# A change to a kernel

A Trainium2 kernel in Tile. Each change is traced through the code before it is run; then its result is given, and at the end why.

## The inputs

From the reference program:

~~~python
D_MODEL = 1024
BATCH = 1
SEQ = 2048
DEPTH = 1
HG_HEADS = 8
HG_DK = 128
HG_DV = D_MODEL // HG_HEADS
HG_CHUNK = 64
RET_HEADS = 8
RET_DV = D_MODEL // RET_HEADS
RET_DK = RET_DV // 2
RET_CHUNK = 128
ROPE_BASE = 10000.0
EPS = 1e-6
HG_Q = HG_HEADS * HG_DK
HG_V = HG_HEADS * HG_DV
RET_Q = RET_HEADS * RET_DK
RET_V = RET_HEADS * RET_DV
SPLITS = [HG_Q, HG_Q, HG_V, HG_V, RET_Q, RET_Q, RET_V, RET_V, D_MODEL, D_MODEL]
D_IN = sum(SPLITS)
kernel_name = "hybrid_hgrn2_retention_gated_block"
_drawn_inputs = setup_inputs
def setup_inputs(seed: int = 0) -> dict:
    key = jax.random.key(seed)
    ks = jax.random.split(key, 12)
    f32 = jnp.float32
    x = jax.random.normal(ks[0], (BATCH, SEQ, D_MODEL), f32)
    c = jax.random.normal(ks[1], (BATCH, D_MODEL), f32)
    norm_g = 1.0 + 0.05 * jax.random.normal(ks[2], (DEPTH, D_MODEL), f32)
    w_ada = 0.5 * D_MODEL ** -0.5 * jax.random.normal(ks[3], (DEPTH, D_MODEL, 3 * D_MODEL), f32)
    b_ada = 0.02 * jax.random.normal(ks[4], (DEPTH, 3 * D_MODEL), f32)
    w_in = D_MODEL ** -0.5 * jax.random.normal(ks[5], (DEPTH, D_MODEL, D_IN), f32)
    hg_lb_logits = 0.5 * jax.random.normal(ks[6], (DEPTH + 1, HG_Q), f32)
    hg_norm_g = 1.0 + 0.05 * jax.random.normal(ks[7], (DEPTH, HG_V), f32)
    ret_norm_g = 1.0 + 0.05 * jax.random.normal(ks[8], (DEPTH, RET_V), f32)
    w_out = D_MODEL ** -0.5 * jax.random.normal(ks[9], (DEPTH, D_MODEL, D_MODEL), f32)
    final_g = 1.0 + 0.05 * jax.random.normal(ks[10], (D_MODEL,), f32)
    return {"x": x, "c": c, "norm_g": norm_g, "w_ada": w_ada, "b_ada": b_ada,
            "w_in": w_in, "hg_lb_logits": hg_lb_logits, "hg_norm_g": hg_norm_g,
            "ret_norm_g": ret_norm_g, "w_out": w_out, "final_g": final_g}
def setup_inputs(seed=0):
    import zlib
    import numpy as np
    out = dict(_drawn_inputs(seed))
    spreads = {}
    factors = {'norm_g': 4.096, 'b_ada': 3.833, 'hg_lb_logits': 8.0, 'hg_norm_g': 8.0, 'ret_norm_g': 8.0}
    for name, (base, spread) in spreads.items():
        noise = np.random.default_rng([zlib.crc32(name.encode()), seed]).standard_normal(out[name].shape)
        drawn = base * np.exp(spread * noise) if base else spread * noise
        out[name] = __import__('jax').numpy.asarray(drawn.astype(out[name].dtype))
    for name, factor in factors.items():
        out[name] = (out[name] * factor).astype(out[name].dtype)
    return out
~~~

## The kernel

This version passes the check below. Parts that the changes do not touch are left out, as marked.

~~~python
from contextlib import ExitStack, contextmanager
from itertools import chain
import concourse.bass as bass
import concourse.tile as tile
from concourse import mybir
from concourse.masks import make_identity
from concourse._compat import with_exitstack
F32 = mybir.dt.float32
F32R = mybir.dt.float32r
I32 = mybir.dt.int32
U8 = mybir.dt.uint8
AF = mybir.ActivationFunctionType
# ... lines 13 to 16 left out
EPS = 1e-6
D = 1024
L = 2048
P = 128
KT = D // P
H = 8
NP = H // 2
SB = 1024
NSB = L // SB
BLK = 512
NBLK = SB // BLK
CH = SB // P
NQP = 3
# ... lines 30 to 33 left out
GAP = 9.0
NPD = 3
@with_exitstack
def tile_hybrid(ctx: ExitStack, tc: tile.TileContext, a: dict, out: bass.AP):
    nc = tc.nc
    V, S, G = nc.vector, nc.scalar, nc.gpsimd
    class InOrder:
        def __init__(self):
            self.on = False
        def matmul(self, **kw):
            made = nc.tensor.matmul(**kw)
            return tc.keep_in_program_order(made) if self.on else made
        def transpose(self, **kw):
            made = nc.tensor.transpose(**kw)
            return tc.keep_in_program_order(made) if self.on else made
    PE = InOrder()
    cpool = ctx.enter_context(tc.tile_pool(name="cpool", bufs=1))
    hpool = ctx.enter_context(tc.tile_pool(name="hpool", bufs=1))
    wpool = ctx.enter_context(tc.tile_pool(name="wpool", bufs=1))
    upool = ctx.enter_context(tc.tile_pool(name="upool", bufs=1))
    dpool = ctx.enter_context(tc.tile_pool(name="dpool", bufs=1, space=DRAM))
# ... lines 55 to 61 stand in the diff
        t = cpool.tile(shape, dt, name=name, tag=name)
        nc.sync.dma_start(out=t, in_=src)
        return t
    lates = []
    def const_(name, shape, src, dt=F32):
        t = cpool.tile(shape, dt, name=name, tag=name)
        lates.append((t, src))
        return t
    def late_consts():
        m32 = upool.tile([P, 512], I32, name="m32", tag="sg", bufs=3)
        nc.sync.dma_start(out=m32[:, 0:66], in_=a["msk"])
        G.tensor_copy(
            out=msk, in_=m32[:, 0:64].rearrange("p (l t) -> p l t", l=4).unsqueeze(2).broadcast_to([P, 4, 16, 16])
        )
        G.tensor_copy(out=dmsk, in_=m32[:, 64:66].unsqueeze(1).broadcast_to([P, 16, 2]))
        for t, src in lates:
            nc.sync.dma_start(out=t, in_=src)
    ident = cpool.tile([P, P], F32, name="ident", tag="ident")
    make_identity(nc, ident)
    mhalf = cpool.tile([P, 1], F32, name="mhalf", tag="mhalf")
    V.memset(mhalf, -0.5)
    ones = cpool.tile([P, P], F32, name="ones", tag="ones")
    V.memset(ones, 1.0)
    cT = const("cT", [P, KT], a["c_t"])
    lg = const("lg", [P, 2 * H], a["lb_t"])
    def rstd_of(dst, ss, width, n, eps=None):
        if eps is None:
            G.tensor_scalar(out=ss, in0=ss, scalar1=1.0 / n, scalar2=EPS, op0=ALU.mult, op1=ALU.add)
        else:
            V.scalar_tensor_tensor(out=ss, in0=ss, scalar=1.0 / n, in1=eps, op0=ALU.mult, op1=ALU.add)
        G.tensor_tensor(out=dst, in0=ss, in1=mhalf.broadcast_to([P, width]), op=ALU.pow)
    lbt = cpool.tile([P, 4 * H], F32, name="lbt", tag="lbt")
    lb = cpool.tile([P, H], F32, name="lb", tag="lb")
    omlb = cpool.tile([P, H], F32, name="omlb", tag="omlb")
    V.tensor_tensor(out=lbt[:, 0:H], in0=lg[:, 0:H], in1=lg[:, H : 2 * H], op=ALU.max)
    V.tensor_tensor(out=lbt[:, H : 2 * H], in0=lg[:, 0:H], in1=lbt[:, 0:H], op=ALU.subtract)
    V.tensor_tensor(out=lbt[:, 2 * H : 3 * H], in0=lg[:, H : 2 * H], in1=lbt[:, 0:H], op=ALU.subtract)
    S.activation(out=lbt[:, H : 3 * H], in_=lbt[:, H : 3 * H], func=AF.Exp)
    V.tensor_tensor(out=lbt[:, 3 * H : 4 * H], in0=lbt[:, H : 2 * H], in1=lbt[:, 2 * H : 3 * H], op=ALU.add)
    V.reciprocal(lbt[:, 3 * H : 4 * H], lbt[:, 3 * H : 4 * H])
    V.tensor_tensor(out=lb, in0=lbt[:, H : 2 * H], in1=lbt[:, 3 * H : 4 * H], op=ALU.mult)
    V.tensor_scalar(out=omlb, in0=lb, scalar1=-1.0, scalar2=1.0, op0=ALU.mult, op1=ALU.add)
    sc = cpool.tile([P, KT], F32, name="sc", tag="sc")
    S.activation(out=sc, in_=cT, func=AF.Sigmoid)
    V.tensor_tensor(out=sc, in0=sc, in1=cT, op=ALU.mult)
    ng = const("ng", [P, KT], a["ng_t"])
    bad = const("bad", [P, 2 * KT], a["bada_t"])
    V.tensor_scalar(out=bad[:, KT : 2 * KT], in0=bad[:, KT : 2 * KT], scalar1=1.0, scalar2=None, op0=ALU.add)
# ... lines 110 to 115 left out
    def ada_row_of_c():
        scb = hpool.tile([P, D], F32, name="scb", tag="h1", bufs=8)
        dgs = upool.tile([P, 2049], F32, name="dgs", tag="k", bufs=1)
        for i in range(2):
            dg = dgs[:, i * 512 : (i + 1) * 512]
            for k4 in range(4):
                kt = 4 * i + k4
                V.tensor_scalar(
                    out=dg[:, k4 * P : (k4 + 1) * P], in0=ident, scalar1=sc[:, kt : kt + 1], scalar2=None, op0=ALU.mult
                )
            ps = dense_ps(f"scp{i}")
            PE.matmul(out=ps, lhsT=ones, rhs=dg, start=True, stop=True)
            V.tensor_copy(out=scb[:, i * 512 : (i + 1) * 512], in_=ps)
        return scb
    def ada(kt, scb):
        m = cpool.tile([P, 2], F32, name=f"modp{kt}", tag=f"modp{kt}")
        for i in range(2):
            w = was[kt, i]
            V.tensor_tensor_reduce(
                out=w, in0=w, in1=scb, scale=1.0, scalar=bad[:, i * KT + kt : i * KT + kt + 1], op0=ALU.mult, op1=ALU.add,
                accum_out=m[:, i : i + 1],
            )
        V.tensor_tensor(out=m[:, 1:2], in0=m[:, 1:2], in1=ng[:, kt : kt + 1], op=ALU.mult)
        modp[kt], amul[kt] = m[:, 0:1], m[:, 1:2]
    def ada_row(j):
        acc = upool.tile([P, 512], F32, name=f"acc{j}", tag="qk", bufs=2)
        bg_ = upool.tile([P, 512], F32, name=f"gate{j}", tag="tr", bufs=3)
        nc.sync.dma_start(out=bg_, in_=a["bgate"][:, j * 512 : (j + 1) * 512].broadcast_to([P, 512]))
        for k2 in range(KT // 2):
            w = wpool.tile([P, 2, 512], F32, name=f"wg{j}_{k2}", tag="raw", bufs=NRAW)
            nc.sync.dma_start(out=w, in_=a["w_gate"][j, 2 * k2 : 2 * k2 + 2].rearrange("k p n -> p k n"))
            for i in range(2):
                kt = 2 * k2 + i
                if kt == 0:
                    V.tensor_scalar(out=acc, in0=w[:, i, :], scalar1=sc[:, 0:1], scalar2=None, op0=ALU.mult)
                else:
                    V.scalar_tensor_tensor(
# ... lines 153 to 159 stand in the diff
    gate = {}
    msk = cpool.tile([P, 4, 16, 16], U8, name="msk", tag="msk")
    dmsk = cpool.tile([P, 16, 2], U8, name="dmsk", tag="dmsk")
    epsx = const_("epsx", [P, H], a["epsx"])
    zeta = const_("zeta", [P, H], a["zeta"])
    gC = const_("gC", [P, NP], a["gC"])
    af = cpool.tile([P, 16, P], F32, name="af", tag="af")
# ... lines 167 to 182 stand in the diff
    class Background:
        def __init__(self):
            self.lanes = []
            self.side = []
            self.late = []
            self.since = 0.0
            self.beat = 0.0
            self.bursts = 0
            self.now = 0.0
            self.posts = []
            self.hold = None
        def burst(self):
            if self.hold is None:
# ... lines 196 to 198 left out
        def one_burst(self):
            self.bursts += 1
            done, now = False, list(self.lanes)
            while now:
                again = []
                for g in now:
                    try:
                        said = next(g)
                    except StopIteration:
                        self.lanes.remove(g)
# ... lines 209 to 211 left out
                    if said == "mid":
                        again.append(g)
                now = again
# ... lines 215 to 220 left out
        def post(self, wait, fn):
            self.posts.append((self.now + wait, fn))
        def deliver(self, all_=False):
            for x in list(self.posts):
                if all_ or x[0] <= self.now:
# ... lines 226 to 236 left out
        def tick(self, w):
            self.since += w
            self.beat += w
            self.now += w
# ... lines 241 to 244 left out
            if self.since >= GAP:
                if self.burst():
                    self.since = 0.0
        def force(self):
            self.since = 0.0
# ... lines 250 to 255 left out
    bg = Background()
    held = {}
    def take(tag, cap):
        while held.get(tag, 0) >= cap:
            if not bg.force():
                raise RuntimeError(f"no {tag} is freed")
        held[tag] = held.get(tag, 0) + 1
# ... lines 263 to 265 left out
    def load_x(t, nm):
        halves = []
        for i in range(2):
            xt = upool.tile([P, 512], F32, name=f"{nm}{t}_{i}", tag="v", bufs=NV)
            nc.sync.dma_start(out=xt, in_=a["x"][t * P : (t + 1) * P, i * 512 : (i + 1) * 512])
            halves.append(xt)
# ... lines 272 to 275 left out
    def x_rstd(t, xt, nm):
        sq = upool.tile([P, 512], F32, name=f"sq{nm}", tag="sg", bufs=3)
        ss = upool.tile([P, 2], F32, name=f"xss{nm}", tag="ss", bufs=4)
        for i in range(2):
            S.activation(out=sq, in_=xt[i], func=AF.Square, accum_out=ss[:, i : i + 1])
        r = upool.tile([P, 2], F32, name=f"xr{nm}", tag="rr", bufs=4)
        V.tensor_tensor(out=r[:, 0:1], in0=ss[:, 0:1], in1=ss[:, 1:2], op=ALU.add)
# ... lines 283 to 287 left out
    def split_h(b, kt, pre):
        hi, lo = pair_h(f"h{b}_{kt}", b % 2)
        h32 = upool.tile([P, 512], F32, name=f"h32_{b}_{kt}", tag="sg", bufs=3)
        S.activation(out=h32, in_=pre, func=AF.Identity, scale=amul[kt], bias=modp[kt])
        if b == 0:
            S.activation(out=hi, in_=h32, func=AF.Copy)
        else:
            V.tensor_copy(out=hi, in_=h32)
        last = V.tensor_tensor(out=lo, in0=h32, in1=hi, op=ALU.subtract)
        hts[b, kt] = (hi, lo)
        return last
    def first_x(t, xt, r):
        for i in range(2):
            if t < 4:
                last = S.activation(out=xt[i], in_=xt[i], func=AF.Copy, scale=r)
            else:
                last = V.tensor_scalar(out=xt[i], in0=xt[i], scalar1=r, scalar2=None, op0=ALU.mult)
        return last
# ... lines 306 to 312 stand in the diff
                )
            pss.append(ps)
        return pss
    rbs = {}
    def block_r(b):
        rb = upool.tile([P, 512], F32, name=f"rb{b}", tag="qk", bufs=2)
        for t in range(4):
            xt = []
            for i in range(2):
                xt.append(upool.tile([P, 512], F32, name=f"xt{b}_{t}_{i}", tag="tr", bufs=3))
                nc.sync.dma_start(out=xt[i], in_=a["x"][(4 * b + t) * P : (4 * b + t + 1) * P, i * 512 : (i + 1) * 512])
            yield
            yield
            r = x_rstd(t, xt, f"b{b}_{t}")
            dg = upool.tile([P, P], F32, name=f"dgr{b}_{t}", tag="jk", bufs=1)
# ... lines 328 to 334 stand in the diff
    def block_h(b):
        xs = {}
        def load(kt):
            take("v", NV)
            xs[kt] = upool.tile([P, 512], F32, name=f"xT{b}_{kt}", tag="v", bufs=NV)
            nc.sync.dma_start(out=xs[kt], in_=a["x_t"][kt, :, b * BLK : (b + 1) * BLK])
        load(0)
        load(1)
        for kt in range(KT):
            while b not in rbs:
                yield True
            x = xs[kt]
            V.tensor_tensor(out=x, in0=x, in1=rbs[b], op=ALU.mult)
            give("v")
            split_h(b, kt, x)
            if kt + 2 < KT:
                load(kt + 2)
            yield
# ... lines 353 to 364 stand in the diff
        def __init__(self):
            self.pairs = [(g, k2) for g in range(len(wseq)) for k2 in range(KT // 2)]
            self.raws = {}
            self.tiles = {}
            self.nraw = 0
            self.nsplit = 0
            self.nfree = 0
            self.ahead = NRAW
        def load(self, upto):
            while self.nraw < min(upto, len(self.pairs)):
                g, k2 = self.pairs[self.nraw]
                key, src = wseq[g]
                w = wpool.tile([P, 2, 512], F32, name=f"w{key[0]}{g}_{k2}", tag="raw", bufs=NRAW)
# ... lines 378 to 384 left out
        def pump(self, limit=RING):
            while self.nsplit < min(self.nfree + limit, KT * len(wseq)):
                i = self.nsplit
                key = wseq[i // KT][0]
                self.load(i // 2 + 1)
                w = self.raws[i // 2][:, i % 2, :]
                hi = wpool.tile([P, 512], F32R, name=f"wh{key[0]}{i}", tag="whi", bufs=RING)
                lo = wpool.tile([P, 512], F32R, name=f"wl{key[0]}{i}", tag="wlo", bufs=RING)
                S.activation(out=hi, in_=w, func=AF.Copy)
# ... lines 394 to 401 left out
    def mm3(ps, lh, rh, first, last):
        PE.matmul(out=ps, lhsT=lh[0], rhs=rh[0], start=first, stop=False)
        PE.matmul(out=ps, lhsT=lh[0], rhs=rh[1], start=False, stop=False)
        return PE.matmul(out=ps, lhsT=lh[1], rhs=rh[0], start=False, stop=last)
    def group_tok(sb, key, c, nm):
        ps = dense_ps(f"{nm}_{sb * CH + c}")
        for kt in range(KT):
            tok_step(sb, key, c, ps, kt)
        return ps
    def group_two(sb, key, c, nm):
        pss = [dense_ps(f"{nm}_{sb * CH + c + i}") for i in range(2)]
        for kt in range(KT):
# ... lines 414 to 416 left out
    def group_toks(sb, key, nm, c0=0, hook=None):
        for c in range(c0, CH - 2):
            yield c, group_tok(sb, key, c, nm)
        if hook:
            hook()
        yield from zip((CH - 2, CH - 1), group_two(sb, key, CH - 2, nm))
    def tok_step(sb, key, c, ps, kt):
        hh = hts[sb * NBLK + c // 4, kt]
# ... lines 425 to 428 left out
        if c == CH - 1:
            ring.release()
        bg.tick(1.0)
    def group_ch(b, key, j, nm, last=False):
        ps = dense_ps(nm)
        for kt in range(KT):
# ... lines 435 to 442 left out
            if last:
                ring.release()
            bg.tick(1.0)
        return ps
    hdone, rdone = {}, {}
    us = {}
    NU = 2 * NBLK
    def unit_f(h, b, i, psf, f, k):
        sg = upool.tile([P, 512], F32, name=f"sgf{h}_{b}", tag="sg", bufs=3)
        S.activation(out=sg, in_=psf, func=AF.Sigmoid)
        if i == 0:
            V.memset(f[:, :, 512:513], 1.0)
        V.tensor_scalar(
            out=f[:, i, 0:512], in0=sg, scalar1=omlb[:, h : h + 1], scalar2=lb[:, h : h + 1], op0=ALU.mult, op1=ALU.add
        )
        V.tensor_scalar(
            out=k[:, i * 512 : (i + 1) * 512], in0=f[:, i, 0:512], scalar1=-1.0, scalar2=1.0, op0=ALU.mult, op1=ALU.add
        )
    def unit_q(h, b, i, psq, q):
        sg = upool.tile([P, 512], F32, name=f"sgq{h}_{b}", tag="sg", bufs=3)
        S.activation(out=sg, in_=psq, func=AF.Sigmoid)
        V.tensor_tensor(out=q[:, i * 512 : (i + 1) * 512], in0=psq, in1=sg, op=ALU.mult)
    def tree(p, sb, f, k, q):
        nm = f"{p}_{sb}"
        NC = 4 * NU
        f0 = upool.tile([P, NU], F32, name=f"f0{nm}", tag="f0", bufs=2)
        V.tensor_copy(out=f0, in_=f[:, :, 0])
        kk = k[:, 0 : NU * 512]
        k16, q16 = (z.rearrange("p (n t) -> p n t", t=16) for z in (kk, q))
        k16j = kk.rearrange("p (j n t) -> p j n t", j=NU, t=16)
        qk0 = upool.tile([P, 32 * NU], F32, name=f"qk0{nm}", tag="qk0", bufs=1)
        V.tensor_tensor(out=qk0, in0=q16[:, :, 0], in1=k16[:, :, 0], op=ALU.mult)
        V.tensor_tensor(
            out=k16j[:, :, :, 0], in0=k16j[:, :, :, 0], in1=f[:, :, 0:512].rearrange("p j (n t) -> p j n t", t=16)[:, :, :, 1],
            op=ALU.mult,
        )
        for li in range(7):
            m = 1 << li
            yield
# ... lines 482 to 491 stand in the diff
                for c in range(NC):
                    for u in range(4):
                        t0 = c * P + u * 32
                        PE.matmul(
                            out=ps[32 * u : 32 * u + 32, c * 16 : (c + 1) * 16].rearrange("p (n m) -> p n m", m=m),
                            lhsT=k[:, t0 : t0 + 32],
                            rhs=q[:, t0 : t0 + 32].rearrange("p (n two m) -> p n two m", two=2, m=m)[:, :, 1, :],
                            start=True,
                            stop=True,
                        )
            else:
                nr = 64 // m
                for n in range(NC * nr):
                    c, r0 = (n // nr, n % nr * 2 * m) if m < 64 else (n // 2, n % 2 * 64)
                    PE.matmul(
                        out=ps[r0 : r0 + m, c * m : (c + 1) * m], lhsT=km[:, n, 0, :], rhs=qm[:, n, 1, :],
                        start=True, stop=True,
                    )
            nb = 512 // (2 * m)
            t_cur = f[:, :, 1:513] if m == 1 else f[:, :, 0 : 2 * nb]
            tv = t_cur.rearrange("p j (n two) -> p j n two", two=2)
            qv = q.rearrange("p (j n two m) -> p j n two m", j=NU, two=2, m=m)[:, :, :, 1, :]
            kv = kk if m >= 16 else k[:, 1 : NU * 512 + 1]
            kv = kv.rearrange("p (j n two m) -> p j n two m", j=NU, two=2, m=m)[:, :, :, 0, :]
            V.tensor_tensor(out=qv, in0=qv, in1=tv[:, :, :, 0:1].broadcast_to([P, NU, nb, m]), op=ALU.mult)
            V.tensor_tensor(out=kv, in0=kv, in1=tv[:, :, :, 1:2].broadcast_to([P, NU, nb, m]), op=ALU.mult)
            if m < 16:
                k0 = k16j[:, :, :, 0]
                V.tensor_tensor(out=k0, in0=k0, in1=t_cur.rearrange("p j (n t) -> p j n t", n=32)[:, :, :, 1], op=ALU.mult)
            V.tensor_tensor(out=f[:, :, 0:nb], in0=tv[:, :, :, 0], in1=tv[:, :, :, 1], op=ALU.mult)
# ... lines 522 to 528 stand in the diff
                    out=ad.rearrange("p c (n two m) -> p (c n) two m", two=2, m=m)[:, :, 1, :],
                    mask=msk[:, li].rearrange("p c (n m) -> p (c n) m", m=m),
                    data=ps[:, 0 : 16 * NC].rearrange("p (n m) -> p n m", m=m),
                )
            elif m == 64:
                for u in range(2):
                    S.activation(
                        out=af[0:64, u:NC:2, 64:P],
                        in_=ps[64 * u : 64 * u + 64, 0 : 32 * NC].rearrange("p (c t) -> p c t", t=64), func=AF.Copy,
                    )
            else:
                for r0 in range(0, P, 2 * m):
                    S.activation(
                        out=af[r0 : r0 + m, :, r0 + m : r0 + 2 * m],
                        in_=ps[r0 : r0 + m, 0 : NC * m].rearrange("p (c t) -> p c t", t=m), func=AF.Copy,
                    )
            if m == 8:
                for r0 in range(0, P, 32):
                    S.activation(out=af[r0 : r0 + 32, :, r0 : r0 + 32], in_=ad[r0 : r0 + 32], func=AF.Copy)
        tl = upool.tile([P, NC], F32, name=f"tl{nm}", tag="tl", bufs=2)
        V.tensor_copy(out=tl.rearrange("p (j c) -> p j c", j=NU), in_=f[:, :, 0:4])
        ff = f.rearrange("p j t -> p (j t)")[:, 0 : NU * 512]
        placed = kk.rearrange("p (c d) -> p c d", c=NC)
        age = {}
        for bb in range(NBLK):
            V.transpose(out=ff[:, bb * 1024 : (bb + 1) * 1024], in_=kk[:, bb * 1024 : (bb + 1) * 1024])
            dk = dpool.tile([P, 1024], F32, name=f"dk{nm}_{bb}", tag="dk", bufs=2 * NBLK)
            def fetch(bb=bb, dk=dk):
                for j in range(4):
                    nc.sync.dma_start(
                        out=placed[32 * j : 32 * j + 32, 8 * bb : 8 * bb + 8, :].rearrange("r c (i t) -> r c i t", i=4),
                        in_=dk.rearrange("(i r) (c j t) -> j r c i t", i=4, c=8, j=4)[j],
                    )
                age[bb] = bg.now
            def store(bb=bb, dk=dk, fetch=fetch):
                nc.sync.dma_start(out=dk, in_=ff[:, bb * 1024 : (bb + 1) * 1024])
                if bb == NBLK - 1:
                    give("f")
                bg.post(4.0, fetch)
            bg.post(5.0 + 2.0 * bb, store)
        for bb in range(NBLK):
            while bb not in age or bg.now < age[bb] + 6.0:
# ... lines 571 to 586 stand in the diff
        scaled = set()
        def scale(b):
            if b and (p, b) in us and b not in scaled:
                for j in range(2):
                    st = state[2 * p + j]
                    V.tensor_scalar(out=st, in0=st, scalar1=us[p, b][3][:, b % NBLK * 2 + j : b % NBLK * 2 + j + 1], scalar2=None, op0=ALU.mult)
                scaled.add(b)
        for b in range(b0, b0 + NBLK):
            while (p, b) not in us:
                yield True
            if b and b not in scaled:
                scale(b)
                yield
            q, ktok, tl, f0 = us[p, b]
            for cc in range(4):
                gc = 4 * b + cc
                last = gc == L // P - 1
# ... lines 604 to 610 stand in the diff
                    vj = v[:, j * P : (j + 1) * P]
                    if not last:
                        PE.matmul(out=po[:, (2 + j) * P : (3 + j) * P], lhsT=ktok[:, sl], rhs=vj, start=True, stop=True)
                    o = po[:, j * P : (j + 1) * P]
                    PE.matmul(out=o, lhsT=af[:, c16, :], rhs=vj, start=True, stop=gc == 0)
                    if gc:
                        PE.matmul(out=o, lhsT=q[:, sl], rhs=state[2 * p + j], start=False, stop=True)
                if not last:
                    for j in range(2):
                        st, c16 = state[2 * p + j], 8 * (b % NBLK) + 4 * j + cc
                        x = po[:, (2 + j) * P : (3 + j) * P]
                        if gc == 0:
                            V.tensor_copy(out=st, in_=x)
                        else:
# ... lines 625 to 631 stand in the diff
                        give("q")
                        give("k")
                    else:
                        scale(b + 1)
                yield
    turned_qk, rot = {}, {}
    def rotate(p, gc, ps):
        nm = f"{p}_{gc}"
        qk = upool.tile([P, 512], F32, name=f"qk{nm}", tag="qk", bufs=2)
        tr = upool.tile([P, 512], F32, name=f"tr{nm}", tag="tr", bufs=3)
        pv = ps.rearrange("p (g d) -> p g d", d=32)
        for dst, tab in ((qk, rot["cos"]), (tr, rot["sin"])):
            V.tensor_tensor(
                out=dst.rearrange("p (g d) -> p g d", d=32),
                in0=pv,
                in1=tab[:, gc % CH * 32 : (gc % CH + 1) * 32].unsqueeze(1).broadcast_to([P, 16, 32]),
                op=ALU.mult,
            )
        qkv = qk.rearrange("p (g two d) -> p g two d", two=2, d=32)
        qsv = tr.rearrange("p (g two d) -> p g two d", two=2, d=32)
        V.tensor_tensor(out=qkv[:, :, 0, :], in0=qkv[:, :, 0, :], in1=qsv[:, :, 1, :], op=ALU.subtract)
        V.tensor_tensor(out=qkv[:, :, 1, :], in0=qkv[:, :, 1, :], in1=qsv[:, :, 0, :], op=ALU.add)
        V.transpose(out=tr, in_=qk)
        kz = upool.tile([P, 256], F32, name=f"kz{nm}", tag="kz", bufs=3)
        last = V.tensor_tensor(
            out=kz.rearrange("p (w j d) -> p w j d", w=2, j=2),
            in0=qk.rearrange("p (w s j d) -> p w s j d", w=2, s=2, j=2)[:, :, 1],
            in1=zeta[:, 2 * p : 2 * p + 4].rearrange("p (w j) -> p w j", w=2).unsqueeze(3).broadcast_to([P, 2, 2, 64]),
            op=ALU.mult,
        )
        bg.hold = last.ins
        dm = dpool.tile([512, P], F32, name=f"qkT{nm}", tag="qkT", bufs=2 * CH)
        dz = dpool.tile([P, 256], F32, name=f"kz{nm}", tag="kzd", bufs=2 * CH)
        def send():
            for i in range(4):
                nc.sync.dma_start(
                    out=dm[:, 32 * i : 32 * i + 32].rearrange("(j a) t -> a j t", a=32),
                    in_=tr[32 * i : 32 * i + 32].rearrange("a (j t) -> a j t", t=32),
                )
            nc.sync.dma_start(out=dz, in_=kz)
# ... lines 672 to 694 stand in the diff
        while n <= CH:
# ... lines 696 to 731 stand in the diff
    def gates(h, gc, ps):
        nm = f"{h}_{gc}"
        sg = upool.tile([P, 512], F32, name=f"sgg{nm}", tag="sg", bufs=3)
        S.activation(out=sg, in_=ps, func=AF.Sigmoid)
        take("ga", NGA)
        ga = upool.tile([P, 256], F32, name=f"ga{nm}", tag="ga", bufs=NGA)
        V.tensor_tensor(out=ga, in0=ps[:, 0:256], in1=sg[:, 0:256], op=ALU.mult)
        V.tensor_tensor(out=ga, in0=ga, in1=sg[:, 256:512], op=ALU.mult)
        return ga
    def merge(h, gc, ga, v):
        j = h % 2
        if not (hdone.get((h // 2, gc)) and rdone.get((h // 2, gc))):
            return False
        ov = v.rearrange("p (g j e) -> p g j e", g=2, j=2)[:, :, j, :]
        gav = ga.rearrange("p (g e) -> p g e", g=2)
        V.tensor_tensor(out=gav, in0=gav, in1=ov, op=ALU.mult)
        if j == 1:
            give("v")
        V.tensor_tensor(out=ga[:, 0:P], in0=ga[:, 0:P], in1=ga[:, P : 2 * P], op=ALU.add)
        V.transpose(out=ga[:, P : 2 * P], in_=ga[:, 0:P])
        def store():
            for i in range(4):
                t0 = gc * P + 32 * i
                nc.sync.dma_start(
                    out=mT_dram[h, :, t0 : t0 + 32].rearrange("(j a) t -> a j t", a=32),
                    in_=ga[32 * i : 32 * i + 32, P : 2 * P].rearrange("a (j t) -> a j t", t=32),
                )
            give("ga")
        bg.post(3.0, store)
        return True
    def do_pair(sb, p, hook):
        h0 = 2 * p
        vs = []
        def keep_v(c, ps):
            take("v", NV)
# ... lines 767 to 781 stand in the diff
            k = upool.tile([P, NU * 512 + 1], F32, name=f"k{p}_{sb}", tag="k", bufs=1)
            q = upool.tile([P, NU * 512], F32, name=f"q{p}_{sb}", tag="q", bufs=1)
            for bb in range(NBLK):
# ... lines 785 to 814 stand in the diff
                gc = sb * CH + c
                ga = gates(h, gc, ps)
                bg.late.append(lambda h=h, gc=gc, ga=ga, c=c: merge(h, gc, ga, vs[c]))
                bg.merges()
                hook(f"g{j}", c)
    def steps(gen, n):
        for _ in range(n):
            if next(gen, None):
                raise RuntimeError("not ready")
    wod = {}
    def load_wo(nh):
        for k2 in range(KT // 2):
            w = wpool.tile([P, 2, 512], F32, name=f"wr{k2}_{nh}", tag="raw", bufs=NRAW)
            nc.sync.dma_start(out=w, in_=a["w_o"][k2, nh])
            for i in range(2):
                hi, lo = pair_h(f"wo{k2}_{nh}_{i}", nh)
                S.activation(out=hi, in_=w[:, i, :], func=AF.Copy)
                V.tensor_tensor(out=lo, in0=w[:, i, :], in1=hi, op=ALU.subtract)
                wod[2 * k2 + i, nh] = (hi, lo)
            yield
    mts = {}
    def out_m(t):
# ... lines 837 to 841 left out
        for q4 in range(2):
# ... lines 843 to 847 left out
            hi = wpool.tile([P, 512], F32R, name=f"mh{t}_{q4}", tag="whi", bufs=RING)
            lo = wpool.tile([P, 512], F32R, name=f"ml{t}_{q4}", tag="wlo", bufs=RING)
            S.activation(out=hi, in_=mr, func=AF.Copy)
            V.tensor_tensor(out=lo, in0=mr, in1=hi, op=ALU.subtract)
            mts[t].append((hi, lo))
    pro = {}
    def hook(sb, p, g, c):
        if g == "a" and p == 0 and c < 4 and sb:
            if c == 0:
                pro["h"] = block_h(2 * sb + 1)
                while 2 * sb + 1 not in rbs:
                    bg.force()
            steps(pro["h"], 2)
        if g == "g0" and p == NP - 1 and sb + 1 < NSB and c == 0:
            bg.side.append(block_r(2 * sb + 2))
        if g == "g1" and p == NP - 1 and sb + 1 < NSB:
            if c == 0:
                bg.side.append(block_r(2 * sb + 3))
            if c == 3:
                pro["h"] = block_h(2 * sb + 2)
                while 2 * sb + 2 not in rbs:
                    bg.force()
# ... lines 870 to 883 left out
    def behind():
        traced = nc.cur_bb.bb.instructions
        with ExitStack() as order:
            for e in (mybir.EngineType.Activation, mybir.EngineType.DVE, mybir.EngineType.PE, mybir.EngineType.Pool):
# ... lines 888 to 890 left out
            yield
    def startup():
# ... lines 893 to 900 left out
        tr, xn, rn = {}, [], []
# ... lines 902 to 910 left out
        pss.append(small_ps("gv0_3", "o"))
        for kt in range(KT):
# ... lines 913 to 915 left out
            if kt + 3 == KT:
# ... lines 917 to 919 left out
                for t in range(4):
                    xn.append(load_x2(4 + t, "xn", both[t // 2][:, t % 2 * 1024 : t % 2 * 1024 + 1024]))
# ... lines 922 to 946 left out
    for sb in range(NSB):
        for p in range(NP):
            do_pair(sb, p, lambda g, c: hook(sb, p, g, c))
    for _ in pro["a"]:
# ... lines 951 to 954 left out
    for j in range(2):
        t = fgs[:, j * 512 : (j + 1) * 512]
        nc.sync.dma_start(out=t, in_=a["fg"][:, j * 512 : (j + 1) * 512].broadcast_to([P, 512]))
        fg.append(t)
    xts, sss = {}, {}
    def out_half(t, nh):
        if nh == 0:
# ... lines 962 to 964 left out
            sss[t] = upool.tile([P, 2], F32, name=f"oss{t}", tag="ss", bufs=4)
        xt, ss = xts[t], sss[t]
        ps = dense_ps(f"ops{t}_{nh}")
        for kt in range(KT):
# ... lines 969 to 971 left out
            bg.tick(1.0)
        yt = upool.tile([P, 512], F32, name=f"y{t}_{nh}", tag="sg", bufs=3)
        V.tensor_tensor(out=yt, in0=ps, in1=gate[nh], op=ALU.mult)
        V.tensor_tensor(out=xt[nh], in0=xt[nh], in1=yt, op=ALU.add)
        S.activation(out=yt, in_=xt[nh], func=AF.Square, accum_out=ss[:, nh : nh + 1])
        if nh == 0:
            return
        r = upool.tile([P, 2], F32, name=f"or{t}", tag="rr", bufs=4)
        V.tensor_tensor(out=r[:, 0:1], in0=ss[:, 0:1], in1=ss[:, 1:2], op=ALU.add)
        rstd_of(r[:, 0:1], r[:, 0:1], 1, D)
        for i in range(2):
            V.scalar_tensor_tensor(out=xt[i], in0=xt[i], scalar=r[:, 0:1], in1=fg[i], op0=ALU.mult, op1=ALU.mult)
            nc.sync.dma_start(out=out[t * P : (t + 1) * P, i * 512 : (i + 1) * 512], in_=xt[i])
        give("v", 2)
    order = [(t, nh) for nh in range(2) for t in range(3)] + [(t, nh) for t in range(3, L // P) for nh in range(2)]
    for t, nh in order:
        while len(mts) < min(t + 3, L // P):
            if len(mts) == CH:
                bg.drain()
# ... lines 991 to 994 left out
    bg.drain()
def _constants():
# ... lines 997 to 999 left out
    ang = (np.arange(L, dtype=f)[:, None] * inv[None, :]).astype(f).astype(np.float64)
    cos, sin = np.cos(ang).astype(f), np.sin(ang).astype(f)
    cos_t = cos.reshape(16, P, 32).transpose(1, 0, 2).reshape(P, 512)
    sin_t = sin.reshape(16, P, 32).transpose(1, 0, 2).reshape(P, 512)
# ... lines 1004 to 1007 left out
    dT = np.where(rel >= 0, 0.125 / xi[:, :, None], 0.0)
    dT = dT.transpose(1, 0, 2).reshape(P, H * P)
    epsx = (EPS / xi**2).T
# ... lines 1011 to 1014 left out
    for m in (1, 2, 4, 8):
# ... lines 1016 to 1018 left out
        msk.append(((s > a0) & (s <= a0 + m)) | ((s == a0) & (a0 % 16 == 0)))
    msk.append(s == np.array([[0, 16]]))
    c = {"cos": cos_t, "sin": sin_t, "dT": dT, "epsx": epsx, "zeta": zeta, "gC": gC}
# ... lines 1022 to 1024 left out
def _layout(x, c, norm_g, w_ada, b_ada, w_in, hg_lb_logits, hg_norm_g, ret_norm_g, w_out, final_g):
# ... lines 1026 to 1032 left out
    for p in range(NP):
        h = (2 * p, 2 * p + 1)
        wa.append(tiles(np.concatenate([cols(o + P * j, P) for j in h for o in (1024, 0)]), 512))
        wb.append(tiles(np.concatenate([cols(o + 64 * j, 64) for o in (4096, 4608) for j in h]), 256))
        wc.append(tiles(np.concatenate([cols(o + P * j, P) for o in (2048, 5120) for j in h]), 512))
    for j in range(H):
        wd.append(tiles(np.concatenate([cols(o + P * j, P) for o in (3072, 6144, 7168, 8192)]), 512))
# ... lines 1040 to 1043 left out
    d = {
        "x": np.asarray(x)[0],
        "x_t": np.asarray(x)[0].T.reshape(KT, P, L),
# ... lines 1047 to 1053 left out
        "w_a": np.stack(wa),
        "w_b": np.stack(wb),
        "w_c": np.stack(wc),
        "w_d": np.stack(wd),
        "w_o": np.asarray(w_out)[0].reshape(KT // 2, 2, P, 2, 512).transpose(0, 3, 2, 1, 4),
        "gn": np.stack([np.asarray(hg_norm_g).reshape(NP, 2 * P), np.asarray(ret_norm_g).reshape(NP, 2 * P)]),
# ... lines 1060 to 1062 left out
def kernel(**inputs):
# ... lines 1064 to 1073 left out
    out = nc.dram_tensor("out_0_dram", (L, D), _mybir.dt.float32, kind="ExternalOutput").ap()
# ... lines 1075 to 1077 left out
    return r.results[0]["out_0_dram"].reshape(1, L, D)
~~~

## The check

Each version is built for the chip and then run in the instruction-level simulator with its race detector on. The run must end, and the outputs must be finite and agree with the reference within bounds. A version can fail by a data race, a semaphore race, a deadlock, NaN or inf, wrong values, a read of memory that it has not written, or a refusal by the build. The simulator fills memory that was never written with NaN and refuses most reads of bytes that still belong to an earlier tile. Tile gives a tile its slot at its first write; tiles of one tag take their slots in the order in which the code first writes them, while other ready work may be reordered; a deadlock over slots is found when the kernel is built. The race detector takes semaphore waits and drains, with what follows from them, as order. Queue order serves between TensorE's matmuls and transposes, except in the row-tile case below; on another engine it does not order a compute instruction's write after an earlier compute instruction's read, whatever the distance. It also counts as data races, when nothing orders them, two engines on one PSUM bank and 32-partition quadrant, reads included; two matmuls from different row tiles of one tiling mode into one bank and quadrant; and two Pool instructions in which different Q7 cores both read or both write the same 16 partitions, the cores being counted from each operand's start partition. A wait on an engine's compute instruction covers its earlier compute instructions. Most reads of SBUF or PSUM bytes last written under another tensor's name are refused, padding included.

## Change 1, to the kernel above

~~~diff
--- before.py
+++ after.py
@@ -55,7 +55,7 @@
     pp = ctx.enter_context(tc.tile_pool(name="pp", bufs=1, space=PSUM))
     def dense_ps(name):
         return pp.tile([P, 512], F32, name=name, tag="pd", bufs=NPD)
-    small = {"o": 3, "sc": 1, "lv": 1}
+    small = {"o": 2, "lv": 1}
     def small_ps(name, tag):
         return pp.tile([P, 512], F32, name=name, tag=tag, bufs=small[tag])
     def const(name, shape, src, dt=F32):
@@ -153,7 +153,7 @@
                         out=acc, in0=w[:, i, :], scalar=sc[:, kt : kt + 1], in1=acc, op0=ALU.mult, op1=ALU.add
                     )
             yield
-        ps = small_ps(f"gps{j}", "sc")
+        ps = small_ps(f"gps{j}", "o")
         PE.matmul(out=ps, lhsT=ones, rhs=acc, start=True, stop=True)
         V.tensor_tensor(out=bg_, in0=ps, in1=bg_, op=ALU.add)
         gate[j] = bg_
@@ -167,16 +167,6 @@
     G.memset(af, 0.0)
     ad = cpool.tile([P, 16, 32], F32, name="ad", tag="ad")
     G.memset(ad, 0.0)
-    qpads = []
-    for i in range(NQP):
-        t = cpool.tile([P, 256], F32, name=f"qpad{i}", tag=f"qpad{i}")
-        V.memset(t, 0.0)
-        qpads.append(t)
-    kpads = []
-    for i in range(NQP):
-        t = cpool.tile([P, 256], F32, name=f"kpad{i}", tag=f"kpad{i}")
-        V.memset(t, 0.0)
-        kpads.append(t)
     state = [cpool.tile([P, P], F32, name=f"st{h}", tag=f"st{h}") for h in range(H)]
     rstate = [cpool.tile([P, P], F32, name=f"rs{p}", tag=f"rs{p}") for p in range(NP)]
     mT_dram = dpool.tile([H, P, L], F32, name="mT_dram", tag="mT_dram")
@@ -306,7 +296,7 @@
     def first_tr(b, xr, kts):
         pss = []
         for kt in kts:
-            ps = small_ps(f"xps{b}_{kt}", ("sc", "lv")[kt % 2])
+            ps = small_ps(f"xps{b}_{kt}", ("o", "lv")[kt % 2])
             for t in range(4):
                 PE.transpose(
                     out=ps[:, t * P : (t + 1) * P], in_=xr[t][kt // 4][:, (kt % 4) * P : (kt % 4 + 1) * P], identity=ident
@@ -328,7 +318,7 @@
             G.tensor_scalar(out=dg, in0=ident, scalar1=r, scalar2=None, op0=ALU.mult)
             yield
             yield
-            ps = small_ps(f"rb{b}_{t}", "sc")
+            ps = small_ps(f"rb{b}_{t}", "o")
             PE.matmul(out=ps[:, 0:P], lhsT=ones, rhs=dg, start=True, stop=True)
             S.activation(out=rb[:, t * P : (t + 1) * P], in_=ps[:, 0:P], func=AF.Copy)
         rbs[b] = rb
@@ -353,12 +343,11 @@
     wseq = []
     for sb in range(NSB):
         for p in range(NP):
-            if sb == 0 and p == 0:
-                wseq += [(("c", sb, p), a["w_c"][p]), (("a", sb, p), a["w_a"][p])]
-            else:
-                wseq += [(("a", sb, p), a["w_a"][p]), (("c", sb, p), a["w_c"][p])]
+            made = [(("a", sb, p), a["w_a"][p])]
             if p % 2 == 0:
-                wseq.append((("b", sb, p), a["w_b"][p : p + 2]))
+                made.append((("b", sb, p), a["w_b"][p : p + 2]))
+            made.insert(0 if sb == p == 0 else len(made), (("c", sb, p), a["w_c"][p]))
+            wseq += made
             wseq.append((("d", sb, 2 * p), a["w_d"][2 * p]))
             wseq.append((("d", sb, 2 * p + 1), a["w_d"][2 * p + 1]))
     class Ring:
@@ -482,10 +471,10 @@
             ps = small_ps(f"lv{nm}_{m}", "lv")
             qm, km = (z.rearrange("p (n two m) -> p n two m", two=2, m=m) for z in (q, kk))
             if m == 1:
-                psd = small_ps(f"ld{nm}", "sc")
+                psd = ps[:, 256 : 256 + 2 * NC]
                 for u in range(4):
                     PE.matmul(
-                        out=psd[32 * u : 32 * u + 32, 0 : 2 * NC], lhsT=ones[:, 0:32],
+                        out=psd[32 * u : 32 * u + 32, :], lhsT=ones[:, 0:32],
                         rhs=qk0.rearrange("p (c u w) -> p c u w", u=4, w=2)[:, :, u, :], start=True, stop=True,
                     )
             if m < 16:
@@ -522,7 +511,7 @@
             if m == 1:
                 V.copy_predicated(
                     out=ad.rearrange("p c (w j) -> p c w j", w=2)[:, :, :, 0], mask=dmsk,
-                    data=psd[:, 0 : 2 * NC].rearrange("p (c w) -> p c w", w=2),
+                    data=psd.rearrange("p (c w) -> p c w", w=2),
                 )
             if m < 16:
                 V.copy_predicated(
@@ -571,16 +560,16 @@
                 yield True
             us[p, sb * NBLK + bb] = (q, kk, tl, f0)
             yield
-    def normed(po, v, off, nm, gn, eps=None):
+    def normed(pos, v, off, nm, gn, eps=None):
         ss = upool.tile([P, 2], F32, name=f"ss{nm}", tag="ss", bufs=4)
         rr = upool.tile([P, 2], F32, name=f"rr{nm}", tag="rr", bufs=4)
         junk = upool.tile([P, P], F32, name=f"jk{nm}", tag="jk", bufs=1)
         for i in range(2):
-            S.activation(out=junk, in_=po[:, i * P : (i + 1) * P], func=AF.Square, accum_out=ss[:, i : i + 1])
+            S.activation(out=junk, in_=pos[i], func=AF.Square, accum_out=ss[:, i : i + 1])
         rstd_of(rr, ss, 2, P, eps)
         for i in range(2):
             V.scalar_tensor_tensor(
-                out=v[:, off + i * P : off + (i + 1) * P], in0=po[:, i * P : (i + 1) * P], scalar=rr[:, i : i + 1],
+                out=v[:, off + i * P : off + (i + 1) * P], in0=pos[i], scalar=rr[:, i : i + 1],
                 in1=gn[:, i * P : (i + 1) * P], op0=ALU.mult, op1=ALU.mult,
             )
     def hgrn_out(p, b0, vs, gn):
@@ -604,7 +593,7 @@
                 while gc % CH >= len(vs):
                     yield True
                 v = vs[gc % CH]
-                po = small_ps(f"poh{p}_{gc}", "o")
+                po = small_ps(f"poh{p}_{gc}", "o" if rdone.get((p, b0 // NBLK * CH + CH - 1)) else "lv")
                 for j in range(2):
                     c16 = 8 * (b % NBLK) + 4 * j + cc
                     sl = slice(c16 * P, (c16 + 1) * P)
@@ -625,7 +614,7 @@
                             V.scalar_tensor_tensor(
                                 out=st, in0=st, scalar=tl[:, c16 : c16 + 1], in1=x, op0=ALU.mult, op1=ALU.add
                             )
-                normed(po, v, 0, f"h{p}_{gc}", gn)
+                normed([po[:, j * P : (j + 1) * P] for j in range(2)], v, 0, f"h{p}_{gc}", gn)
                 hdone[p, gc] = True
                 if cc == 3:
                     if b == b0 + NBLK - 1:
@@ -672,23 +661,19 @@
             for w in range(2):
                 turned_qk[p + w, gc] = (dm[256 * w : 256 * w + 256], dz[:, P * w : P * w + P])
         bg.post(4.0, send)
-    def retention(p, sb, vs, gn, dT):
+    def retention(p, sb, vs, gn, dT, go):
         h0 = 2 * p
         g0 = sb * CH
-        kTs, scms, age = {}, {}, {}
+        qks, kzs, scms, age = {}, {}, {}, {}
+        rows = [slice(64 * j, 64 * j + 64) for j in range(2)]
         def fetch(n):
             g = g0 + n
             dm, dz = turned_qk[p, g]
-            kz, qT = kpads[n % NQP], qpads[n % NQP]
-            kTs[n] = upool.tile([P, P], F32, name=f"kT{p}_{g}", tag="kT", bufs=NQP)
+            qks[n] = upool.tile([P, 2, P], F32, name=f"rqk{p}_{g}", tag="rqk", bufs=NQP)
+            kzs[n] = upool.tile([P, P], F32, name=f"rkz{p}_{g}", tag="rkz", bufs=NQP)
             def load():
-                for j in range(2):
-                    r = slice(64 * j, 64 * j + 64)
-                    nc.sync.dma_start(out=qT[r, j * P : (j + 1) * P], in_=dm[r])
-                nc.sync.dma_start(
-                    out=kz.rearrange("p (a b) -> p a b", b=64)[:, 0:4:3, :], in_=dz.rearrange("p (a b) -> p a b", b=64)
-                )
-                nc.sync.dma_start(out=kTs[n], in_=dm[P : 2 * P])
+                nc.sync.dma_start(out=qks[n], in_=dm.rearrange("(s p) t -> p s t", s=2))
+                nc.sync.dma_start(out=kzs[n], in_=dz)
                 age[n] = bg.now
             bg.post(4.0, load)
         n = nf = 0
@@ -696,36 +681,39 @@
             if nf < CH and nf <= n + 1 and (p, g0 + nf) in turned_qk:
                 fetch(nf)
                 nf += 1
-            if n < CH and (n not in age or bg.now < age[n] + 6.0):
+            if not go or n > len(vs) or (n < CH and (n not in age or bg.now < age[n] + 6.0)):
                 yield True
                 continue
+            m, g = n - 1, g0 + n - 1
+            last = g == L // P - 1
+            pt = pp.tile([P, 2, 512], F32, name=f"rt{p}_{g0 + n}", tag="rt", bufs=1)
+            x = pt[:, 0, P : 2 * P]
             if n < CH:
-                pt = small_ps(f"rt{p}_{g0 + n}", "sc")
-                PE.matmul(out=pt[:, 0:256], lhsT=kTs[n], rhs=qpads[n % NQP], start=True, stop=True)
-                scms[n] = upool.tile([P, 256], F32, name=f"scm{p}_{g0 + n}", tag="scm", bufs=2)
-                V.tensor_tensor(out=scms[n], in0=pt[:, 0:256], in1=dT, op=ALU.mult)
+                for j, r in enumerate(rows):
+                    PE.matmul(out=pt[:, j, 0:P], lhsT=qks[n][r, 1, :], rhs=qks[n][r, 0, :], start=True, stop=True)
             if n:
-                m, g = n - 1, g0 + n - 1
-                po = small_ps(f"por{p}_{g}", "o")
-                kz, qT = kpads[m % NQP], qpads[m % NQP]
+                pos = [small_ps(f"por{p}_{g}_{j}", "o")[:, 0:P] for j in range(2)]
                 vb = [vs[m][:, (2 + j) * P : (3 + j) * P] for j in range(2)]
-                x = po[:, 2 * P : 3 * P]
-                last = g == L // P - 1
+                if g:
+                    for j, r in enumerate(rows):
+                        PE.matmul(out=pos[j], lhsT=qks[m][r, 0, :], rhs=rstate[p][r, :], start=True, stop=False)
                 if not last:
-                    for j in range(2):
-                        PE.matmul(out=x, lhsT=kz[:, j * P : (j + 1) * P], rhs=vb[j], start=j == 0, stop=j == 1)
-                for j in range(2):
-                    o = po[:, j * P : (j + 1) * P]
-                    PE.matmul(out=o, lhsT=scms[m][:, j * P : (j + 1) * P], rhs=vb[j], start=True, stop=g == 0)
-                    if g:
-                        PE.matmul(out=o, lhsT=qT[:, j * P : (j + 1) * P], rhs=rstate[p], start=False, stop=True)
+                    for j, r in enumerate(rows):
+                        PE.matmul(out=x[r, :], lhsT=kzs[m][:, r], rhs=vb[j], start=True, stop=True)
+            if n < CH:
+                scms[n] = upool.tile([P, 2, P], F32, name=f"scm{p}_{g0 + n}", tag="scm", bufs=2)
+                V.tensor_tensor(out=scms[n], in0=pt[:, :, 0:P], in1=dT.rearrange("p (j t) -> p j t", j=2), op=ALU.mult)
+            if n:
                 if g == 0:
                     V.tensor_copy(out=rstate[p], in_=x)
                 elif not last:
                     V.scalar_tensor_tensor(
                         out=rstate[p], in0=rstate[p], scalar=gC[:, p : p + 1], in1=x, op0=ALU.mult, op1=ALU.add
                     )
-                normed(po, vs[m], 2 * P, f"r{p}_{g}", gn, epsx[:, h0 : h0 + 2])
+                yield "mid"
+                for j in range(2):
+                    PE.matmul(out=pos[j], lhsT=scms[m][:, j], rhs=vb[j], start=g == 0, stop=True)
+                normed(pos, vs[m], 2 * P, f"r{p}_{g}", gn, epsx[:, h0 : h0 + 2])
                 rdone[p, g] = True
             n += 1
             yield
@@ -767,15 +755,18 @@
             v = upool.tile([P, 512], F32, name=f"v{p}_{sb * CH + c}", tag="v", bufs=NV)
             S.activation(out=v, in_=ps, func=AF.Copy)
             vs.append(v)
-        def start_lanes():
-            gns = [upool.tile([P, 256], F32, name=f"gn{sb}_{p}_{i}", tag=f"gn{i}", bufs=1) for i in range(2)]
-            for i in range(2):
-                nc.sync.dma_start(out=gns[i], in_=a["gn"][i, p : p + 1, :].broadcast_to([P, 256]))
+        go = []
+        def start_ret():
             dT = upool.tile([P, 256], F32, name=f"dT{sb}_{p}", tag="dT", bufs=1)
             nc.sync.dma_start(out=dT, in_=a["dT"][:, h0 * P : (h0 + 2) * P])
-            bg.lanes.insert(0, retention(p, sb, vs, gns[1], dT))
-            bg.lanes.append(hgrn_out(p, sb * NBLK, vs, gns[0]))
-        def do_a():
+            gn = upool.tile([P, 256], F32, name=f"gr{sb}_{p}", tag="gn1", bufs=1)
+            nc.sync.dma_start(out=gn, in_=a["gn"][1, p : p + 1, :].broadcast_to([P, 256]))
+            bg.lanes.insert(0, retention(p, sb, vs, gn, dT, go))
+        def start_hgrn():
+            gn = upool.tile([P, 256], F32, name=f"gh{sb}_{p}", tag="gn0", bufs=1)
+            nc.sync.dma_start(out=gn, in_=a["gn"][0, p : p + 1, :].broadcast_to([P, 256]))
+            bg.lanes.append(hgrn_out(p, sb * NBLK, vs, gn))
+        def do_a(hook_last=None):
             for tag in "fkq":
                 take(tag, 1)
             f = upool.tile([P, NU, 513], F32, name=f"f{p}_{sb}", tag="f", bufs=1)
@@ -785,30 +776,43 @@
                 b = sb * NBLK + bb
                 for j in range(2):
                     h, i = h0 + j, 2 * bb + j
+                    if hook_last and i == 2 * NBLK - 1:
+                        hook_last()
                     unit_f(h, b, i, group_ch(b, ("a", sb, p), 2 * j, f"gf{h}_{b}"), f, k)
                     hook("a", 2 * i)
                     unit_q(h, b, i, group_ch(b, ("a", sb, p), 2 * j + 1, f"gq{h}_{b}", bb == NBLK - 1 and j == 1), q)
                     hook("a", 2 * i + 1)
-            bg.since = GAP - 4.0
-            bg.lanes.append(tree(p, sb, f, k, q))
+            return tree(p, sb, f, k, q)
+        def do_b(hook_last):
+            if p % 2 == 0:
+                for c, ps in group_toks(sb, ("b", sb, p), f"gr{p}", 0, hook_last):
+                    rotate(p, sb * CH + c, ps)
+        def do_c():
+            for c, ps in group_toks(sb, ("c", sb, p), f"gv{p}", len(vs)):
+                keep_v(c, ps)
+        if p == 0:
+            for nm in ("cos", "sin"):
+                rot[nm] = upool.tile([P, 256], F32, name=f"{nm}{sb}", tag=nm, bufs=1)
+                nc.sync.dma_start(out=rot[nm], in_=a[nm][:, sb * 256 : (sb + 1) * 256])
         if sb == 0 and p == 0:
             first = startup()
             PE.on = True
             for c, ps in enumerate(first):
                 keep_v(c, ps)
+            do_c()
+            bg.lanes.append(do_a())
+            bg.since = GAP - 4.0
+            go.append(True)
+            start_hgrn()
+            do_b(start_ret)
         else:
-            do_a()
-        for c, ps in group_toks(sb, ("c", sb, p), f"gv{p}", len(vs), start_lanes if p % 2 else None):
-            keep_v(c, ps)
-        if sb == 0 and p == 0:
-            do_a()
-        if p == 0:
-            for nm in ("cos", "sin"):
-                rot[nm] = upool.tile([P, 256], F32, name=f"{nm}{sb}", tag=nm, bufs=1)
-                nc.sync.dma_start(out=rot[nm], in_=a[nm][:, sb * 256 : (sb + 1) * 256])
-        if p % 2 == 0:
-            for c, ps in group_toks(sb, ("b", sb, p), f"gr{p}", 0, start_lanes):
-                rotate(p, sb * CH + c, ps)
+            made = do_a(start_ret if p % 2 else None)
+            do_b(start_ret)
+            bg.lanes.append(made)
+            start_hgrn()
+            go.append(True)
+            bg.since = GAP - 4.0
+            do_c()
         for j in range(2):
             h = h0 + j
             for c, ps in group_toks(sb, ("d", sb, h), f"gg{h}"):
~~~

### Trace

1. Hunks in order.
- `small`: "o" 3→2, "sc" removed, "lv" 1.
- `ada_row`, `first_tr`, `block_r`: former "sc" tiles use "o".
- `qpads`, `kpads` and their zero memsets are removed.
- `wseq`: "b" moves ahead of "c", except for sb=p=0, which stays c, a, b.
- `tree`: `psd` becomes columns 256:288 of the "lv" tile.
- `normed`: takes a list of APs.
- `hgrn_out`: `po` takes "o" or "lv", according to `rdone`.
- `retention`: new tags "rqk", "rkz" and "rt", 64-row matmuls, `yield "mid"`, gate `go`.
- `do_pair`: lane starts split, phase order changed.

2. PSUM space. Before: pd 3 + o 3 + sc 1 + lv 1 = 8 banks. After: pd 3 + o 2 + lv 1, plus "rt" `[P, 2, 512]` F32 = 4096 bytes = 2 banks. Total 8, which fits. SBUF falls by 6×1024 + 3×512 = 7680 bytes and gains 3×1024 + 3×512 = 4608.

3. `psd` in the tree. NU=4, NC=16, so the level matmuls fill columns 0:256 and `psd` is 256:288, disjoint. Every matmul there is `start=True, stop=True`, so bits cleared by one do not spoil another. Both `copy_predicated` reads come from the same tile, so Tile orders them behind PE. Closed.

4. New retention operands. `dm` holds 256 rows: s=0 is q (j, d), s=1 is k. The old code read `dm[r]` for q and `dm[P : 2 * P]` for k, so `qks[n][:,0]` and `[:,1]` match. `dz` is 128 columns (j, d), so `kzs[m][:, r]` is head j. Each DMA fills its whole tile, so no zero padding is needed. Scores: lhsT k (64×128), rhs q, giving [s, t], as before with `dT` at j·128. `x[r]` = k_jᵀ v_j, rows 64j, the old padded sum. The state term reads `rstate[p][r]` with q rows r, both starting at 64j. Values agree.

5. Row tiles. Can two row tiles meet in one bank? Scores j=0 and j=1 go to `pt[:, 0]` and `pt[:, 1]`, separate banks. State products go to `pos[0]` and `pos[1]`, separate "o" tiles. `x[r, :]` shares bank 0 with score 0, but contracts all 128 rows with 64 columns, another tiling mode. The later `scms` matmul into `pos[j]` also uses all 128 rows. The Trainium skill's PSUM page names different row tiles of one tiling mode as the colliding pair; none is found.

6. Accumulation bits. `pos[j]` gets `start=True, stop=False` and then, after "mid", `start=g == 0`. For g=0 no state matmul exists and the later one starts; for g>0 it accumulates, and the bank has no other writer meanwhile. In `pt` bank 0 the two `x` starts clear bits only, and the scores are complete. Per the PSUM page, clearing does not touch data. Closed.

7. VectorE reads `pt[:, :, 0:P]` across two banks in one instruction. The advanced-details page says that TRN2 allows several PSUM banks in one read. `scms` has one PSUM input and `dT` in SBUF; the state update has one PSUM input. Legal. At sb=1, n=8, `pt` is named but neither written nor read, so no instruction touches it; at n=0 the `x` view is not accessed.

8. Slots within retention. At step n the live `qks` are n-1, n and (since `nf <= n + 1`) n+1: three, NQP=3. `scms` needs n and m: two. `rt` is read by V before "mid", so the next first write can proceed.

9. "o" across "mid". With `PE.on`, matmuls keep program order, and retention holds both "o" slots while other lanes step. A third "o" tile written there would wait on releases that need later matmuls. Would `hgrn_out` of the same p do so? `rdone.get((p, b0 // NBLK * CH + CH - 1))` is key sb·8+7, set only at n=8; until then it takes "lv". Closed for the same pair.

10. `hgrn_out(p)` against `retention(p+1)`? `do_a` begins with `take(tag, 1)` for f, k, q, and k and q are given at cc==3 of hgrn's last block, after its last `po`. So hgrn(p) has no `po` left when p+1 begins. Closed.

11. `retention(p)` against `retention(p+1)`? Both holding pairs of "o" would lock. Shortest distance is p=0 to p=1: start at the last two "b" groups (16 ticks), d groups 128, then 48 ticks of `do_a` until `hook_last`: 192. Fetch wait is 4+6 ticks, prefetched one ahead; bursts come at about 9. Two steps take about three bursts, so nine steps take about 122 ticks, and under 162 even at 18 each. Others: from go, c 64 + d 128 + a 48 = 240 for p=2 to 3; more for 1 to 2. The forces in `take` only add bursts. Retention has ended each time.

12. "lv" sharing. Each tree level allocates, fills and evacuates `ps` without an inner yield; each `po` step ends with `normed` before `yield`. The next tree is appended after hgrn(p) ended. No tile of "lv" is held over a switch.

13. Startup and side users of "o". `gv0_3` holds one "o" and `xps` uses the other, alternating with "lv"; formerly "sc" also had one slot, so no list needed more than one there. `gps` and `rb` are filled and evacuated in one go. Whether `ada_row` or `block_r` can step during "mid" depends on left-out lines and on where `ada_row` is queued, which is left out too. `block_r` is appended to `bg.side`, and the printed `while now` loop re-steps the "mid" lanes over `self.lanes` alone.

14. Weight order. sb=p=0 consumes c, a, b, d, d: `made.insert(0, c)`. Other even p: a, b, c; odd: a, c. The code calls `do_a`, `do_b`, `do_c` in that order. `group_toks` releases at c=7 in each phase; `do_c` starts from `len(vs)`, so startup's chunks are not repeated.

15. Gating. `n > len(vs)` lets n=8 pass with eight v tiles and `vs[m]` always exists. `go` is set before `do_c` on ordinary pairs and before `do_b` on the first, so `take("v")` can be served by merges. `rot` is loaded at p=0 before any rotate of that sb; for sb=1 the former users ended in p=2.

16. Weighing. No certain fault is found. The riskiest access is the pair of "o" tiles held across `yield "mid"` under program order; `"o" if rdone.get(...) else "lv"` together with the `take` on k and q closes it for the hgrn lanes, and tick distances for retention. A deadlock through unseen scheduling of `ada_row` is the remaining risk. The forecast is a pass.

Verdict before the run: it passes the check (chance of passing: 77 in 100).

### Result

The version deadlocked.

~~~text
DeadlockException: Deadlock detected!
Tile gr1_0_10088 (needed by I-10089, InstDMACopy from kernel.py::763) is waiting for a slot of tag 'gn1' of pool 'upool' (bufs=1); all of that tag's slots are held by gr0_3_7469.
Tile gh1_0_10215 (needed by I-10216, InstDMACopy from kernel.py::767) is waiting for a slot of tag 'gn0' of pool 'upool' (bufs=1); all of that tag's slots are held by gh0_3_7576.
Tile whd137_8806 (needed by I-8808, InstActivation from kernel.py::382) is waiting for a slot of tag 'whi' of pool 'wpool' (bufs=9); all of that tag's slots are held by whd128_7569, whd129_8200, whd130_8212, whd131_8224, whd132_8236, whd133_8246, whd134_8319, whd135_8329, whd136_8341.
Tile wd17_2_8810 (needed by I-8811, InstDMACopy from kernel.py::371) is waiting for a slot of tag 'raw' of pool 'wpool' (bufs=2); all of that tag's slots are held by wd17_0_8250, wd17_1_8333.
Tile xT2_0_9245 (needed by I-9246, InstDMACopy from kernel.py::330) is waiting for a slot of tag 'v' of pool 'upool' (bufs=8); all of that tag's slots are held by v3_0_7613, v3_1_7738, v3_2_7839, v3_3_7961, v3_4_8087, v3_5_8116, v3_6_8345, v3_7_8347.
Tile f1_1_11939 (needed by I-11977, InstMemset from kernel.py::443) is waiting for a slot of tag 'f' of pool 'upool' (bufs=1); all of that tag's slots are held by f0_1_9486.
Tile jkh3_0_8556 (needed by I-8557, InstActivation from kernel.py::568) is waiting for a slot of tag 'jk' of pool 'upool' (bufs=1); all of that tag's slots are held by dgr2_0_8527.
Tile rb2_0_8605 (needed by I-8606, InstMatmult from kernel.py::44) is waiting for a slot of tag 'o' of pool 'pp' (bufs=2); all of that tag's slots are held by por3_6_0_8538, por3_6_1_8539.
Tile xt2_2_1_8756 (needed by I-8757, InstDMACopy from kernel.py::313) is waiting for a slot of tag 'tr' of pool 'upool' (bufs=3); all of that tag's slots are held by xt2_1_0_8608, xt2_1_1_8610, xt2_2_0_8754.
[cut]
~~~

## Trying a fix

The message, though cut, holds a ring of two tags. `dgr2_0` holds the only "jk" slot until its reader, the matmul into `rb2_0`. That matmul waits for "o", held by `por3_6_0` and `por3_6_1`, whose last readers are in `normed`, which needs "jk" for its junk behind `jkh3_0`, itself waiting for `dgr2_0`. `block_r` writes `dg`, yields twice and only then allocates `ps`, letting both lanes in between. The change's `small_ps(f"rb{b}_{t}", "o")` set it off: the old "sc" was freed without "jk". The "gn1", "gn0" and ring waits likely follow. A repair must break the ring. Using "lv" would not: `poh3_0` holds it behind `jkh3_0`. A tag of its own for `dg` does, keeping both yields; no other printed tile shares "jk".

~~~diff
--- before.py
+++ after.py
@@ -315,5 +315,5 @@
             yield
             r = x_rstd(t, xt, f"b{b}_{t}")
-            dg = upool.tile([P, P], F32, name=f"dgr{b}_{t}", tag="jk", bufs=1)
+            dg = upool.tile([P, P], F32, name=f"dgr{b}_{t}", tag="dgr", bufs=1)
             G.tensor_scalar(out=dg, in0=ident, scalar1=r, scalar2=None, op0=ALU.mult)
             yield
~~~

`jkh3_0` and the junk tile of `por3_6` no longer wait for `dgr2_0`, so "o" is freed and the `rb2_0` matmul can run. The new tag costs 512 bytes per partition against 3072 that the change saved. What remains is a side lane likely stepping only after "mid" is resumed, and a race between the 64-row and 128-row matmuls into `pos`, which the deadlock would have hidden. A pass is more likely than not. Chance of passing: 77 in 100.

The patched version passed the check.

The run confirms that a separate tag for `dg` ends the deadlock; the patched version was not run on a chip. It is a cure: the slot ring is gone, no order is added, and both yields and the whole of change 1 stay. It gives up 512 of the 3072 bytes saved per partition. No second fault showed. That moving rb to "lv" alone would lock was not run. How the side lane is stepped stands in left-out lines; that both lanes came between `dg` and rb is read from the tile numbers in the message: 8527 for `dgr2_0`, 8538 and 8539 for `por3_6`, 8556 for `jkh3_0`, then 8605 for `rb2_0`.

## Why change 1 failed

The check's description gives the rule that decides: tiles of one tag get their slots in the order of their first writes, and a deadlock over slots is found when the kernel is built. Before the change rb shared "sc" with retention's score tile, which a VectorE multiply by `dT` evacuated into `scms` without a "jk" tile, so a `dg` held across yields was harmless.

On a chip. The build stops while the instructions are being ordered, so no program exists and nothing reaches a chip.

The trace in hindsight. Step 13 failed: "`gps` and `rb` are filled and evacuated in one go" looked only at the PSUM tile, not at its operand `dg`, written two yields earlier. Steps 8 and 9 listed the slots of rqk, scm, rt and "o", yet never asked what `normed` needs to release `pos`; its line `tag="jk", bufs=1` answers that.

Tracing `dg`, `yield`, `yield`, rb with a retention step between would have found the fault. The `yield "mid"` that step 16 ranked riskiest is not needed for it, since the two yields in `block_r` suffice (not run without it).

Step 16's remaining risk, `ada_row`, is not the fault reported; its weighing left out `block_r`, and its forecast of a pass was wrong. Step 11's tick count bears on overlap between pairs, whereas this fault lies in pair 3 with `block_r` beside it; its "ended each time" assumed that retention could progress.

To carry over. When a change moves a tile to another tag, draw the slot waits across all tags: what each holder needs before release, including scratch tiles such as `junk`, and whether an operand of the moved tile already holds such a slot when a holder's code comes in between, as across a yield.
